# A change to a kernel

A Trainium2 kernel in Tile for eight cores. Each change is traced through the code before it is run; then its result is given, and at the end why.

## The inputs

From the reference program:

~~~python
D_MODEL = 1024
BATCH = 1
SEQ = 512
DEPTH = 1
HEAD_DIM = 64
H_FOX = 8
H_DSA = 8
W_FOX = H_FOX * HEAD_DIM
W_DSA = H_DSA * HEAD_DIM
MIX_WIDTH = W_FOX + W_DSA
H_IDX = 8
D_IDX = 64
TOPK_MAX = 256
Q_BLOCK = 128
EPS = 1e-6
IN_WIDTHS = (
    W_FOX, W_FOX, W_FOX,
    H_FOX,
    W_FOX,
    W_DSA, W_DSA, W_DSA,
    H_IDX * D_IDX,
    D_IDX,
    H_IDX,
    W_DSA,
)
N_IN = sum(IN_WIDTHS)
IN_SPLITS = tuple(int(v) for v in np.cumsum(IN_WIDTHS)[:-1])
kernel_name = "hybrid_fox_dsa_adaln_block"
_drawn_inputs = setup_float32
def setup_float32(seed: int = 0) -> dict:
    key = jax.random.key(0)
    ks = jax.random.split(key, 10)
    f32 = jnp.float32
    x = jax.random.normal(ks[0], (BATCH, SEQ, D_MODEL), f32)
    c = jax.random.normal(ks[1], (BATCH, D_MODEL), f32)
    w_mod = jax.random.normal(ks[2], (DEPTH, D_MODEL, 3 * D_MODEL), f32) * (0.5 * D_MODEL ** -0.5)
    b_mod = jax.random.normal(ks[3], (DEPTH, 3 * D_MODEL), f32) * 0.02
    norm_gain = 1.0 + 0.05 * jax.random.normal(ks[4], (DEPTH, D_MODEL), f32)
    w_in = jax.random.normal(ks[5], (DEPTH, D_MODEL, N_IN), f32) * (D_MODEL ** -0.5)
    b_forget = jax.random.normal(ks[6], (DEPTH, H_FOX), f32) * 0.1
    w_out = jax.random.normal(ks[7], (DEPTH, MIX_WIDTH, D_MODEL), f32) * (MIX_WIDTH ** -0.5)
    final_gain = 1.0 + 0.05 * jax.random.normal(ks[8], (D_MODEL,), f32)
    return {"x": x, "c": c, "w_mod": w_mod, "b_mod": b_mod, "norm_gain": norm_gain,
            "w_in": w_in, "b_forget": b_forget, "w_out": w_out, "final_gain": final_gain}
def setup_float32(seed=0):
    import zlib
    import numpy as np
    out = dict(_drawn_inputs(seed))
    spreads = {}
    factors = {'b_mod': 3.366, 'norm_gain': 2.771, 'b_forget': 8.0}
    for name, (base, spread) in spreads.items():
        noise = np.random.default_rng([zlib.crc32(name.encode()), seed]).standard_normal(out[name].shape)
        drawn = base * np.exp(spread * noise) if base else spread * noise
        out[name] = __import__('jax').numpy.asarray(drawn.astype(out[name].dtype))
    for name, factor in factors.items():
        out[name] = (out[name] * factor).astype(out[name].dtype)
    return out
def setup_inputs():
    return {k: jnp.asarray(v).astype(jnp.bfloat16) for k, v in setup_float32(0).items()}
~~~

## The kernel

This version passes the check below. Lines that stand in the diff are not repeated here, as marked.

~~~python
from contextlib import ExitStack
import numpy as np
import ml_dtypes
import concourse.bass as bass
from concourse import mybir
from concourse.masks import make_identity
bf = mybir.dt.bfloat16
f32 = mybir.dt.float32
AF = mybir.ActivationFunctionType
OP = mybir.AluOpType
AX = mybir.AxisListType
EIGHT = ("core_a", "core_b", "hbm")
GROUPS = [list(range(8))]
NEG = -1.0e30
FLOOR = -1.0e29
def input_shard_spec():
    return {
        "x": (None, EIGHT, None),
        "w_mod": (None, None, EIGHT),
        "w_out": (None, EIGHT, None),
    }
O_QA, O_KA, O_VA, O_F, O_GA = 0, 512, 1024, 1536, 1544
O_QB, O_KB, O_VB, O_QI, O_KI, O_WI, O_GB = 2056, 2568, 3080, 3592, 4104, 4168, 4176
def _tables():
    p = np.arange(128)
    sel = np.zeros((128, 2, 4, 8, 16), np.float32)
    for lane in p:
        r = lane % 64
        sel[lane, lane // 64, r // 16, :, r % 16] = 1.0
    r = p % 64
    s = 256 * (p // 64)[:, None] + np.arange(256)[None, :]
    mk = np.zeros((128, 8, 256), np.float32)
    for c in range(8):
        t = 128 * (r // 16) + 16 * c + (r % 16)
        mk[:, c] = np.where(s > t[:, None], NEG, 0.0) + -1e-20 * s
    slope = 2.0 ** (-(np.arange(8) + 1.0))
    al = np.zeros((2, 1040 + 4096), np.float32)
    for h in range(8):
        for b in range(4):
            c = 16 + (h * 4 + b) * 32
            al[:, c : c + 16] = 2.0 ** (-(h + 1.0))
    k = np.arange(512)
    al[0, 1040:] = np.tile(256 * (k // 256), 8)
    al[1, 1040:] = np.tile(k % 256, 8)
    return (
        sel.reshape(128, 1024).astype(ml_dtypes.bfloat16),
# ... lines 47 to 53 stand in the diff
    d_sel = nc.inline_tensor(sel_np, "t_sel")
    d_mk = nc.inline_tensor(mk_np, "t_mk")
    d_al = nc.inline_tensor(al_np, "t_al")
    out = outs[0][0]
    with tc.tile_pool(name="sb", bufs=1) as sb, tc.tile_pool(
        name="ps", bufs=1, space=bass.MemoryType.PSUM
    ) as ps, tc.manual_schedule(), ExitStack() as stack:
        def psum(name, tag="mm", bufs=2, dtype=f32):
            return ps.tile([128, 512], dtype, tag=tag, bufs=bufs, name=name)
        def crit(name):
            return psum(name, "c", 1)
        def big(name):
            return psum(name, "big", 4)
        def sbt(shape, dtype, name, **kw):
            return sb.tile(list(shape), dtype, name=name, **kw)
        NSEM = 14
        used = iter(range(NSEM))
        def send(dst, src, pat, kind, stream, **kw):
            recv = cc.sems[next(used)]
            inc = cc.remote_dma_broadcast_einops(dst, src, remote_sem=recv, **{kind: pat}, **kw)
            cc.wait_inc(recv, inc, acquire=[dst])
        def exchange(dst, src, stream):
            send(dst, src.rearrange("d (s r) -> d s r", s=8), "H d S r -> S d H r", "rearrange", stream)
        def by_owner(ap):
            return ap.rearrange("d (s b i) -> d b s i", s=8, b=4)
        def nat(ap):
            return ap.rearrange("d (b s i) -> d b s i", s=8, b=4)
        xT = [sbt([128, 8, 256], bf, "xT%d" % h) for h in range(2)]
        xN = sbt([128, 8, 512], bf, "xN")
        modA = sbt([128, 8, 7], f32, "modA")
        RfA = sbt([128, 8, 64], f32, "RfA")
        qio = sbt([128, 8, 64], f32, "qio")
        woA = sbt([128, 8, 1024], bf, "woA")
        vbA = sbt([128, 8, 256], bf, "vbA")
        kbA = sbt([66, 8, 512], bf, "kbA")
        qbo = sbt([64, 8, 64], bf, "qbo")
        sgbo = sbt([128, 8, 64], bf, "sgbo")
        yao = sbt([128, 8, 64], bf, "yao")
        oN = sbt([128, 2, 4, 2, 256], bf, "oN")
        shared = [t[:] for t in (*xT, xN, modA, RfA, qio, woA, vbA, kbA, qbo, sgbo, yao, oN)]
        cc = stack.enter_context(tc.collective(replica_groups=GROUPS, shared_outs=shared, sems=NSEM))
# ... lines 95 to 101 stand in the diff
        st = sbt([32, 128], bf, "st")
# ... lines 103 to 108 stand in the diff
        pid = nc.sync.partition_id()
# ... lines 110 to 117 stand in the diff
        nc.scalar.activation(dum[:, 0:1], zz[0:1, 0:1], AF.Tanh)
        ident = sbt([128, 128], bf, "ident")
        make_identity(nc, ident[:])
        pidp = nc.gpsimd.partition_id()
        expo = sbt([128, 2], f32, "expo")
        nc.gpsimd.memset(expo[:, 0:1], -0.5)
        nc.gpsimd.memset(expo[:, 1:2], 0.5)
        i2f = sbt([128, 64], f32, "i2f")
        nc.vector.tensor_tensor(i2f[:], ident[:, 0:64], ident[:, 64:128], OP.add)
        i4 = sbt([128, 32], f32, "i4")
        nc.vector.tensor_reduce(i4[:], ident[:].rearrange("k (c m) -> k m c", c=4), AX.X, OP.add)
        pair = sbt([128, 4, 32], f32, "pair")
        nc.vector.tensor_copy(pair[:], i4[:].unsqueeze(1).broadcast_to([128, 4, 32]))
        c1 = sbt([4, 1], f32, "c1")
        nc.vector.tensor_copy(c1[:], ident[0:4, 2:3])
        c0 = sbt([4, 1], f32, "c0")
        nc.vector.tensor_scalar(c0[:], c1[:], -1.0, 1.0, OP.mult, OP.add)
        tm0 = sbt([128, 512], bf, "tm0")
        nc.gpsimd.memset(tm0[:], 1.0)
        nc.gpsimd.affine_select(
            tm0[:, 0:128], tm0[:, 0:128], pattern=[[1, 128]], compare_op=OP.is_ge, fill=0.0, base=0, channel_multiplier=-1
        )
        causal = sbt([128, 128], bf, "causal")
        nc.gpsimd.memset(causal[:], 0.0)
        nc.gpsimd.affine_select(
            causal[:], causal[:], pattern=[[-1, 128]], compare_op=OP.is_ge, fill=NEG, base=0, channel_multiplier=1
        )
        i2d = sbt([128, 128], f32, "i2d")
        nc.vector.tensor_copy(i2d[:].rearrange("k (a m) -> k a m", a=2), i2f[:].unsqueeze(1).broadcast_to([128, 2, 64]))
        swap = sbt([128, 2, 64], f32, "swap")
        nc.vector.tensor_copy(swap[:, 0, :], ident[:, 64:128])
        nc.vector.tensor_copy(swap[:, 1, :], ident[:, 0:64])
        qz = sbt([66, 16 + 1024], bf, "qz")
        po = [ps.tile([128, 512], f32, tag="o", bufs=1, name="po0")]
        def warm(n, t):
            for _ in range(n):
                nc.tensor.matmul(t[:], zz[:, 0:128], zz[:], start=True, stop=True)
        ptr = psum("ptr", dtype=bf)
        for j in range(4):
            nc.tensor.transpose(ptr[:, 128 * j : 128 * j + 128], xo[:, 128 * j : 128 * j + 128], ident[:])
        ptc = psum("ptc", dtype=bf)
        nc.tensor.transpose(ptc[:, 0:8], stc[:], ident[0:8, 0:8])
        xto = sbt([128, 8, 64], bf, "xto")
        nc.vector.tensor_copy(
            xto[:].rearrange("p (h j) t -> p j h t", h=2),
            ptr[:].rearrange("p (j h t) -> p j h t", j=4, h=2),
        )
        send(xT[0][:], xto[:, 0:4, :].rearrange("p k t -> p (k t)"), "R p f -> S p R f", "repeat", "x")
        cT = sbt([128, 8], f32, "cT")
        nc.vector.tensor_copy(cT[:], ptc[:, 0:8])
        th = sbt([128, 8], f32, "th")
        nc.scalar.activation(th[:], cT[:], AF.Tanh, scale=0.5)
        sq = sbt([128, 512], bf, "sq")
        ssq = sbt([128, 1], f32, "ssq")
        nc.scalar.activation(sq[:], xo[:], AF.Square, accum_out=ssq[:])
        caf = sbt([128, 8], f32, "caf")
        nc.vector.scalar_tensor_tensor(caf[:], th[:], 1.0, cT[:], OP.add, OP.mult)
        ca = sbt([128, 8, 2], bf, "ca")
# ... lines 176 to 182 stand in the diff
        nc.vector.tensor_scalar(ms[:], pss[:, 0:1], 1.0 / 1024, 1e-6, OP.mult, OP.add)
        st2 = sbt([128, 2], f32, "st2")
        nc.gpsimd.tensor_tensor(st2[:], ms[:].broadcast_to([128, 2]), expo[:], OP.pow)
        warm(WARM0, po[0])
        mod = sbt([128, 7], f32, "mod")
        nc.vector.memset(mod[:], 0.0)
        ivh = sbt([64, 1], bf, "ivh")
        nc.vector.tensor_copy(ivh[:], st2[0:64, 1:2])
        nc.vector.tensor_copy(mod[0:64, 3:7], ivh[:].broadcast_to([64, 4]))
        nc.vector.tensor_tensor(mod[0:64, 4:5], st2[0:64, 1:2], ivh[:], OP.subtract)
        xn = sbt([128, 512], bf, "xn")
        nc.vector.tensor_scalar(xn[:], xo[:], st2[:, 0:1], None, OP.mult)
        pm = psum("pmod")
        for j in range(3):
            for k in range(8):
                nc.tensor.matmul(
                    pm[:, 2 * j : 2 * j + 2], wm[:, k, 128 * j : 128 * j + 128], ca[:, k, :], start=k == 0, stop=k == 7
                )
        nc.vector.tensor_reduce(mod[:, 0:3], pm[:, 0:6].rearrange("p (j l) -> p j l", l=2), AX.X, OP.add)
        send(modA[:], mod[:], "R p f -> S p R f", "repeat", "m")
        send(xT[1][:], xto[:, 4:8, :].rearrange("p k t -> p (k t)"), "R p f -> S p R f", "repeat", "x")
        pso = crit("pso")
        nc.tensor.matmul(pso[:, 0:64], st2[0:64, 0:1].broadcast_to([64, 128]), i2f[0:64, :], start=True, stop=True)
        sto = sbt([128, 64], f32, "sto")
# ... lines 207 to 226 stand in the diff
        fg = sbt([128, 256], bf, "fg")
# ... lines 228 to 243 stand in the diff
        b4 = sbt([4, 136], bf, "b4")
        xR = sbt([128, 8, 512], bf, "xR")
        xTo = sbt([128, 8, 64], bf, "xTo")
        p1 = crit("p1")
        def xk(k):
            return xT[k // 4][:, :, 64 * (k % 4) : 64 * (k % 4) + 64]
        def heads(ap):
            return ap.rearrange("p (r t) -> p r t", r=8)
        def modulate(k, eng):
            src, dst = xN[:, :, 64 * k : 64 * k + 64], heads(xR[:, k, :])
            if eng is nc.scalar:
# ... lines 255 to 269 stand in the diff
        def fold(t, c, d):
            nc.vector.tensor_copy(bh[:, c:d], t[0:4, c:d])
# ... lines 272 to 292 stand in the diff
            if k == 5:
                pbw = psum("pbw")
                for kk in range(8):
                    nc.tensor.matmul(pbw[0:4, 128:136], shl[:, kk, :], Wq[:, kk, 128:136], start=kk == 0, stop=kk == 7)
        nc.scalar.copy(inv4[:], pinv[0:4, :])
        fold(pbi, 0, 128)
        nc.tensor.matmul(p1[:], b4[:, 0:128], inv4[:], start=False, stop=True)
        aw = sbt([128, 8, 8], f32, "aw")
        nc.vector.tensor_tensor(aw[:], Wq[:, :, 128:136], am[:].unsqueeze(2).broadcast_to([128, 8, 8]), OP.mult)
# ... lines 302 to 307 stand in the diff
        nc.gpsimd.tensor_copy(
            invo[:].rearrange("o (b i) -> o b i", i=16),
            inv4[:].rearrange("o (b s i) -> o s b i", s=8, i=16)[:, bass.ds(pidp, 1)].rearrange("o s b i -> o (s b) i"),
        )
        qi = sbt([64, 512], f32, "qi")
        ki = sbt([128, 512], f32, "ki")
        nc.scalar.copy(by_owner(qi[:]), nat(p1[0:64, :]))
        exchange(qio[64:128], qi[:], "qi")
        nc.vector.tensor_tensor(ki[64:128, :], p1[64:128, :], Rf[64:128, :], OP.mult)
        nc.scalar.copy(ki[0:64, :], ki[64:128, :])
        nc.gpsimd.tensor_copy(Wa[0:1, 0, 0:1], qi[0:1, 0:1])
        modulate(0, nc.gpsimd)
        modulate(1, nc.gpsimd)
        load_w(Wa[:, :, 0:64], O_QA)
        load_w(Wa[:, :, 64:128], O_KA)
# ... lines 323 to 330 stand in the diff
        nc.sync.dma_start(out=selt[:], in_=d_sel[:, :])
        nc.sync.dma_start(out=qz[64:66, :], in_=d_al[:, 0:1040])
        nc.sync.dma_start(out=kbA[64:66].rearrange("e h t -> e (h t)"), in_=d_al[:, 1040:5136])
        for q in range(4):
            nc.sync.dma_start(
                out=fg[32 * q : 32 * q + 32, :],
                in_=ins["final_gain"][None, 256 * q : 256 * q + 256].broadcast_to([32, 256]),
            )
        pw = psum("pw")
        for e in range(2):
            o = pw[64 * e : 64 * e + 64, 0:4]
            for k in range(8):
# ... lines 343 to 348 stand in the diff
        for p_ in range(4):
            nc.vector.tensor_scalar(Wd[:, p_, :], i2f[:], wown[:, p_ : p_ + 1], None, OP.mult)
        woS = sbt([128, 1024], bf, "woS")
        for h in range(2):
            pg = psum("pg")
            for j in range(4):
                nc.tensor.matmul(
                    pg[:, 128 * j : 128 * j + 128], gb16[:, 4 * h + j : 4 * h + j + 1].broadcast_to([128, 128]), ident[:],
                    start=True, stop=True,
                )
            gr = sbt([128, 512], bf, "gr", bufs=2)
            nc.scalar.copy(gr[:], pg[:])
# ... lines 361 to 366 stand in the diff
        rel = sbt([128, 4, 512], f32, "rel")
        tiles = {}
        order = (2, 0, 3, 1)
        for p_ in order:
            t = tiles[p_] = big("sc")
            u = slice(64 * (p_ // 2), 64 * (p_ // 2) + 64)
            nc.tensor.matmul(
                t[:], qio[u, 2 * p_ : 2 * p_ + 2, :].rearrange("d h r -> d (h r)"), ki[u, :], start=True, stop=True
            )
        psc = crit("psc")
        for i, p_ in enumerate(order):
            if i % 2:
                nc.scalar.activation(rel[:, p_, :], tiles[p_][:], AF.Relu)
            else:
                nc.vector.tensor_scalar(rel[:, p_, :], tiles[p_][:], 0.0, None, OP.max)
            for f in range(2):
                nc.tensor.matmul(
                    psc[64 * f : 64 * f + 64, 0:256], Wd[:, p_, :], rel[:, p_, 256 * f : 256 * f + 256],
                    start=i == 0, stop=i == 3,
# ... lines 386 to 391 stand in the diff
        wk = sbt([128, 256], f32, "wk")
        state = dict(cur=sc, i=0)
        def rounds(n):
            for _ in range(n):
                i = state["i"]
                nc.vector.max(vals[:, 8 * i : 8 * i + 8], state["cur"][:])
                if i < 15:
                    nc.vector.match_replace(wk[:], vals[:, 8 * i : 8 * i + 8], state["cur"][:], 2 * NEG)
                    state["cur"] = wk
                state["i"] = i + 1
        def proj(w, name):
            t = psum(name)
            for k in range(8):
                nc.tensor.matmul(t[:], w[:, k, :], xR[:, k, :], start=k == 0, stop=k == 7)
# ... lines 406 to 439 stand in the diff
            t = big("fs")
# ... lines 441 to 456 stand in the diff
        send(kbA[0:64], kb[64:128], "R p f -> S p R f", "repeat", "kb")
        qb = sbt([64, 512], bf, "qb")
        nc.scalar.mul(by_owner(qb[:]), nat(p3[0:64, :]), 0.125)
        exchange(qbo[:], qb[:], "qb")
        nc.gpsimd.tensor_copy(
            qz[0:64, 16:1040].rearrange("d (hb i) -> d hb i", i=32)[:, :, 0:16],
            qbo[:].rearrange("d h (b i) -> d (h b) i", i=16),
        )
        ptA = sbt([128, 4, 512], bf, "ptA")
        fx = {}
        def fox1(b):
            n = 128 * (b + 1)
            lg = sbt([128, 512], f32, "lg", bufs=2)
            nm = sbt([128, 1], f32, "nm", bufs=2)
            nc.vector.tensor_tensor_reduce(lg[:, 0:n], fs[b][:, 0:n], bcu[:, 0:n], 1.0, NEG, OP.add, OP.max, nm[:])
            nmn = sbt([128, 1], f32, "nmn", bufs=2)
            nc.scalar.mul(nmn[:], nm[:], -1.0)
            pb = sbt([128, 512], bf, "pb", bufs=4)
            rs = sbt([128, 1], f32, "rs", bufs=4)
            nc.scalar.activation(pb[:, 0:n], lg[:, 0:n], AF.Exp, bias=nmn[:], accum_out=rs[:])
            fx[b] = pb, rs
        def fox2(b):
            pb, rs = fx[b]
            rc = sbt([128, 1], f32, "rc", bufs=4)
            nc.vector.reciprocal(rc[:], rs[:])
            dg = sbt([128, 128], bf, "dg", bufs=4)
            if b < 2:
                nc.gpsimd.tensor_scalar(dg[:], ident[:], rc[:], None, OP.mult)
            else:
                nc.scalar.activation(dg[:], ident[:], AF.Copy, scale=rc[:])
            fx[b] = pb, dg
        def fox3(b):
            n = 128 * (b + 1)
            pb, dg = fx[b]
            pt = psum("pt")
            for j in range(b + 1):
                nc.tensor.matmul(
                    pt[:, 128 * j : 128 * j + 128], pb[:, 128 * j : 128 * j + 128], dg[:], start=True, stop=True
# ... lines 495 to 510 stand in the diff
        nc.scalar.mul(g2[:], p4[:], 0.5)
# ... lines 512 to 522 stand in the diff
            t = big("dl")
            for e in range(2):
                for p_ in range(4):
                    h = 2 * p_ + e
                    q0 = 16 + (h * 4 + b) * 32 - 16 * e
                    nc.tensor.matmul(
                        t[32 * p_ : 32 * p_ + 32, 0:n], qz[:, q0 : q0 + 32], kbA[:, h, 0:n],
# ... lines 530 to 550 stand in the diff
            n = 128 * (b + 1)
            t = dl[b]
            s0, s1 = selt[:, 128 * b : 128 * b + 128], selt[:, 512 + 128 * b : 640 + 128 * b]
            m = min(n, 256)
            nc.tensor.matmul(t[:, 0:m], s0, m_[:, 0:m], start=False, stop=n <= 256)
            if n > 256:
                nc.tensor.matmul(t[:, 256:n], s1, m_[:, 0 : n - 256], start=False, stop=True)
        def dsa_exp(b):
            n = 128 * (b + 1)
            t = dl[b]
            nm = sbt([128, 1], f32, "nmB", bufs=4)
            nc.vector.tensor_reduce(nm[:], t[:, 0:n], AX.X, OP.max, negate=True)
            pb = sbt([128, 512], bf, "pbB", bufs=4)
            rs = sbt([128, 1], f32, "rsB", bufs=4)
            nc.scalar.activation(pb[:, 0:n], t[:, 0:n], AF.Exp, bias=nm[:], accum_out=rs[:])
            dx[b] = pb, rs
        def dsa_diag(b):
            pb, rs = dx[b]
            rc = sbt([128, 1], f32, "rcB", bufs=4)
            nc.vector.reciprocal(rc[:], rs[:])
            dg = sbt([128, 128], bf, "dgB", bufs=4)
            nc.vector.tensor_scalar(dg[:], ident[:], rc[:], None, OP.mult)
            dx[b] = pb, dg
        def dsa_t(b, j0=0, j1=None):
            pb, dg = dx[b]
            pt = big("ptb") if j0 else psum("ptb")
            for j in range(j0, j1 or b + 1):
                nc.tensor.matmul(
                    pt[:, 128 * j : 128 * j + 128], pb[:, 128 * j : 128 * j + 128], dg[:], start=True, stop=True
                )
            return pt
        def dsa_put(b, pt, j0, j1, act):
            dst = ptB[:, j0:j1, :, b, :]
            src = pt[:, 128 * j0 : 128 * j1].rearrange("p (j h i) -> p j h i", h=8, i=16)
            if act:
                nc.scalar.copy(dst, src)
            else:
                nc.vector.tensor_copy(dst, src)
        nc.scalar.copy(yao[64:128, 0::2, :], yao[0:64, 1::2, :])
        po.append(crit("po1"))
        for g in range(2):
            for k in range(2):
                for h in range(4):
                    nc.tensor.matmul(
                        po[g][32 * h : 32 * h + 32, 128 * k : 128 * k + 128],
                        xTo[:, 2 * h + k, 32 * g : 32 * g + 32], ident[:],
                        start=k == 0, stop=False, tile_position=(0, 32 * h),
                    )
        def out_proj(g, y, w0, last):
            for p_ in range(4):
                for h in range(4):
                    nc.tensor.matmul(
                        po[g][32 * h : 32 * h + 32, 0:256], y(p_), woA[:, w0 + p_, 256 * h : 256 * h + 256],
                        start=False, stop=last and p_ == 3, tile_position=(0, 32 * h),
                    )
        dsa_mask(0, mb0)
        rounds(16 - state["i"])
        dsa_exp(0)
        psw = psum("psw")
        nc.tensor.matmul(psw[:, 0:128], swap[:].rearrange("p a b -> p (a b)"), vals[:, ::-1], start=True, stop=True)
        out_proj(0, lambda p_: yao[:, 2 * p_, 0:32], 0, False)
        mg = sbt([128, 128], f32, "mg")
        nc.vector.scalar_tensor_tensor(mg[:], vals[:], FLOOR, psw[:, 0:128], OP.max, OP.max)
        thr = sbt([128, 1], f32, "thr")
        nc.vector.tensor_reduce(thr[:], mg[:], AX.X, OP.min)
        mb = sbt([128, 256], bf, "mb")
        nc.vector.tensor_scalar(mb[:], sc[:], thr[:], NEG, OP.is_lt, OP.mult)
# ... lines 618 to 628 stand in the diff
            py = big("py")
            for p_ in range(4):
                for e in range(2):
                    h = 2 * p_ + e
                    nj = 2 * g + 2
                    for j in range(nj):
                        b0 = max(j, 2 * g)
                        nc.tensor.matmul(
                            py[64 * e : 64 * e + 64, 32 * p_ + 16 * (b0 - 2 * g) : 32 * p_ + 32],
                            vbA[:, h, 64 * j : 64 * j + 64],
                            ptB[:, j, h, b0 : 2 * g + 2, :].rearrange("p b i -> p (b i)"),
                            start=j == 0, stop=j == nj - 1,
                        )
            yb = sbt([128, 4, 32], bf, "yb", bufs=2)
            nc.vector.tensor_tensor(
                yb[:], py[:, 0:128].rearrange("p (a r) -> p a r", a=4), sgbo[:, 0::2, 32 * g : 32 * g + 32], OP.mult
            )
            return yb
        fin = {}
        def finish_a(g):
            sq2 = sbt([128, 256], bf, "sq2", bufs=2)
            ssq2 = sbt([128, 1], f32, "ssq2", bufs=2)
            nc.scalar.activation(sq2[:], po[g][:, 0:256], AF.Square, accum_out=ssq2[:])
            pss2 = psum("pss2")
            nc.tensor.matmul(pss2[:, 0:1], pair[:].rearrange("k a r -> k (a r)"), ssq2[:], start=True, stop=True)
            fin[g] = pss2
        def finish_b(g):
            ms2 = sbt([128, 1], f32, "ms2", bufs=2)
            nc.vector.tensor_scalar(ms2[:], fin[g][:, 0:1], 1.0 / 1024, 1e-6, OP.mult, OP.add)
            rstd2 = sbt([128, 1], f32, "rstd2", bufs=2)
            nc.gpsimd.tensor_tensor(rstd2[:], ms2[:], expo[:, 0:1], OP.pow)
            on = sbt([128, 256], bf, "on", bufs=2)
            nc.vector.scalar_tensor_tensor(on[:], po[g][:, 0:256], rstd2[:], fg[:], OP.mult, OP.mult)
            send(oN[:, g], on[:], "R (h b i) f -> S (R i) h b f", "repeat", "o%d" % g, sizes=dict(h=4, b=2, i=16))
        def store(g):
            for b in range(2):
                eng = nc.sync if b == 0 else nc.scalar
                r0 = 256 * g + 128 * b
                eng.dma_start(out=out[r0 : r0 + 128, :].rearrange("p (h f) -> p h f", h=4), in_=oN[:, g, :, b, :])
        pt1 = dsa_t(1)
        dsa_put(1, pt1, 0, 2, True)
        pt2 = dsa_t(2)
        dsa_put(2, pt2, 0, 3, False)
        yb0 = attend(0)
        pt3 = dsa_t(3, 0, 2), dsa_t(3, 2, 4)
        out_proj(0, lambda p_: yb0[:, p_, :], 4, True)
        dsa_put(3, pt3[0], 0, 2, True)
        dsa_put(3, pt3[1], 2, 4, False)
        yb1 = attend(1)
        finish_a(0)
        out_proj(1, lambda p_: yb1[:, p_, :], 4, True)
        finish_b(0)
        finish_a(1)
        finish_b(1)
        store(0)
        store(1)
~~~

## The check

Each version is built for the chip and then run in the instruction-level simulator with its race detector on. The run must end, and the outputs must be finite and agree with the reference within bounds. A version can fail by a data race, a semaphore race, a deadlock, NaN or inf, wrong values, a read of memory that it has not written, or a refusal by the build. The simulator fills memory that was never written with NaN and refuses most reads of bytes that still belong to an earlier tile. Tile gives a tile its slot at its first write; tiles of one tag take their slots in the order in which the code first writes them, while other ready work may be reordered; a deadlock over slots is found when the kernel is built.

## Change 1, to the kernel above

~~~diff
--- before.py
+++ after.py
@@ -47,7 +47,7 @@
         mk.reshape(128, 2048),
         al.astype(ml_dtypes.bfloat16),
     )
-WARM0, WARM1 = 3, 5
+WARM0, WARM1 = 1, 4
 def kernel(tc, ins, outs):
     nc = tc.nc
     sel_np, mk_np, al_np = _tables()
@@ -95,7 +95,8 @@
         wi = ins["w_in"][0].rearrange("(k p) n -> p k n", p=128)
         Wq = sbt([128, 8, 136], bf, "Wq")
         Wa = sbt([128, 8, 128], bf, "Wa")
-        Wv = sbt([128, 8, 129], bf, "Wv")
+        Wv = sbt([128, 8, 128], bf, "Wv")
+        wf = sbt([128, 8, 1], bf, "wf")
         Wb = sbt([128, 8, 256], bf, "Wb")
         xo = sbt([128, 512], bf, "xo")
         stc = sbt([8, 128], bf, "stc")
@@ -103,6 +104,8 @@
         wm = sbt([128, 8, 384], bf, "wm")
         nc.sync.dma_start(out=xo[0:64, :], in_=ins["x"][0][:, 0:512])
         nc.scalar.dma_start(out=xo[64:128, :], in_=ins["x"][0][:, 512:1024])
+        nc.scalar.dma_start(out=st[0:8, :], in_=ins["norm_gain"][0].rearrange("(k p) -> k p", p=128))
+        nc.scalar.dma_start(out=st[8:32, :], in_=ins["b_mod"][0].rearrange("(k p) -> k p", p=128))
         nc.sync.dma_start(out=stc[:], in_=ins["c"][0].rearrange("(k p) -> k p", p=128))
         nc.sync.dma_start(out=wm[:], in_=ins["w_mod"][0].rearrange("(k p) n -> p k n", p=128))
         nc.sync.dma_start(out=Wq[:, :, 64:128], in_=wi[:, :, O_KI : O_KI + 64])
@@ -110,8 +113,6 @@
         def load_w(dst, off, n=64):
             nc.sync.dma_start(out=dst, in_=wi[:, :, bass.ds(pid * n + off, n)])
         load_w(Wq[:, :, 0:64], O_QI)
-        nc.sync.dma_start(out=st[0:8, :], in_=ins["norm_gain"][0].rearrange("(k p) -> k p", p=128))
-        nc.sync.dma_start(out=st[8:32, :], in_=ins["b_mod"][0].rearrange("(k p) -> k p", p=128))
         zz = sbt([128, 512], bf, "zz")
         nc.vector.memset(zz[:], 0.0)
         dum = sbt([1, 4], f32, "dum")
@@ -176,7 +177,7 @@
         nc.vector.tensor_copy(ca[:, :, 0], caf[:])
         nc.vector.tensor_tensor(ca[:, :, 1], caf[:], ca[:, :, 0], OP.subtract)
         nc.vector.memset(qz[0:64], 0.0)
-        warm(2, po[0])
+        warm(1, po[0])
         pss = crit("pss")
         nc.tensor.matmul(pss[:, 0:1], i2d[:], ssq[:], start=True, stop=True)
         ms = sbt([128, 1], f32, "ms")
@@ -207,20 +208,15 @@
         nc.vector.tensor_copy(sto[:], pso[:, 0:64])
         Rf = RfA[:].rearrange("p r t -> p (r t)")
         send(RfA[:], sto[:], "R p t -> S p R t", "repeat", "st")
+        pst = psum("pst", dtype=bf)
+        nc.tensor.transpose(pst[:, 0:32], st[:], ident[0:32, 0:32])
         ptn = psum("ptn", dtype=bf)
         for j in range(4):
             nc.tensor.transpose(ptn[:, 128 * j : 128 * j + 128], xn[:, 128 * j : 128 * j + 128], ident[:])
-        pst = psum("pst", dtype=bf)
-        nc.tensor.transpose(pst[:, 0:32], st[:], ident[0:32, 0:32])
         stT = sbt([128, 32], f32, "stT")
         nc.vector.tensor_copy(stT[:], pst[:, 0:32])
         opb = sbt([128, 8], f32, "opb")
         nc.vector.tensor_scalar(opb[:], stT[:, 16:24], 1.0, None, OP.add)
-        xnto = sbt([128, 8, 64], bf, "xnto")
-        nc.vector.tensor_copy(
-            xnto[:].rearrange("p (h j) t -> p j h t", h=2),
-            ptn[:].rearrange("p (j h t) -> p j h t", j=4, h=2),
-        )
         mk = sbt([128, 256], f32, "mk")
         selt = sbt([128, 1024], bf, "selt")
         wo = sbt([128, 1024], bf, "wo")
@@ -228,16 +224,21 @@
         bfg = sbt([128, 1], bf, "bfg")
         nc.vector.tensor_copy(Wq[0:1, 0, 128:129], sto[0:1, 0:1])
         nc.sync.dma_start(out=Wq[:, :, 128:136], in_=wi[:, :, O_WI : O_WI + 8])
-        send(xN[:], xnto[:].rearrange("p k t -> p (k t)"), "R p f -> S p R f", "repeat", "xn")
+        load_w(wf[:], O_F, n=1)
+        nc.sync.dma_start(out=bfg[:], in_=ins["b_forget"][:, bass.ds(pid, 1)].broadcast_to([128, 1]))
         warm(WARM1, po[0])
         modc = sbt([128, 24], f32, "modc")
         nc.vector.tensor_scalar(modc[:].rearrange("p (r j) -> p r j", j=3), modA[:, :, 0:3], 0.5, None, OP.mult)
         am = sbt([128, 8], f32, "am")
         nc.vector.tensor_tensor(am[:], modc[:, 8:16], opb[:], OP.add)
         nc.vector.tensor_tensor(am[:], am[:], stT[:, 0:8], OP.mult)
+        sh = sbt([128, 8], f32, "sh")
+        nc.vector.tensor_tensor(sh[:], modc[:, 0:8], stT[:, 8:16], OP.add)
         modb = sbt([64, 8, 4], bf, "modb")
-        sh = sbt([128, 8], f32, "sh")
+        nc.vector.tensor_copy(modb[:], modA[0:64, :, 3:7])
         shl = sbt([128, 8, 4], bf, "shl")
+        nc.vector.tensor_copy(shl[:, :, 0:3], sh[:].unsqueeze(2).broadcast_to([128, 8, 3]))
+        nc.vector.tensor_tensor(shl[:, :, 3], sh[:], shl[:, :, 0], OP.subtract)
         WH = sbt([128, 8, 136], bf, "WH")
         WL = sbt([128, 8, 136], bf, "WL")
         inv4 = sbt([4, 512], bf, "inv4")
@@ -255,15 +256,6 @@
                 eng.activation(dst, src, AF.Identity, scale=am[:, k : k + 1], bias=sh[:, k : k + 1])
             else:
                 eng.tensor_scalar(dst, src, am[:, k : k + 1], sh[:, k : k + 1], OP.mult, OP.add)
-        for h in range(2):
-            xTf = xT[h][:].rearrange("p r f -> p (r f)").rearrange("p (b e k q i) -> p e q b k i", b=4, e=2, k=4, q=4)
-            nc.gpsimd.tensor_copy(
-                xTo[:, 4 * h : 4 * h + 4, :].rearrange("p k (b i) -> p b k i", i=16),
-                xTf[:, bass.ds(pidp // 4, 1), bass.ds(pidp % 4, 1)].rearrange("p e q b k i -> p (e q b) k i"),
-            )
-        nc.vector.tensor_tensor(sh[:], modc[:, 0:8], stT[:, 8:16], OP.add)
-        nc.vector.tensor_copy(modb[:], modA[0:64, :, 3:7])
-        nc.vector.tensor_copy(shl[:, :, 0:3], sh[:].unsqueeze(2).broadcast_to([128, 8, 3]))
         bh = sbt([4, 136], bf, "bh")
         bd = sbt([4, 136], f32, "bd")
         bh0 = sbt([4, 136], f32, "bh0")
@@ -272,21 +264,34 @@
             nc.vector.tensor_scalar(bh0[:, c:d], bh[:, c:d], c0[:], None, OP.mult)
             nc.vector.tensor_tensor(bd[:, c:d], t[0:4, c:d], bh[:, c:d], OP.subtract)
             nc.vector.scalar_tensor_tensor(b4[:, c:d], bd[:, c:d], c1[:], bh0[:, c:d], OP.mult, OP.add)
+        pinv = psum("pinv")
+        for r in range(8):
+            nc.tensor.matmul(
+                pinv[0:4, 64 * r : 64 * r + 64], modb[:, r, :], ident[0:64, 0:64], start=True, stop=True
+            )
         for k in range(8):
             nc.scalar.activation(WH[:, k, 0:128], Wq[:, k, 0:128], AF.Copy, scale=am[:, k : k + 1])
             nc.vector.scalar_tensor_tensor(
                 WL[:, k, 0:128], Wq[:, k, 0:128], am[:, k : k + 1], WH[:, k, 0:128], OP.mult, OP.subtract
             )
-            if k == 1:
-                nc.vector.tensor_tensor(shl[:, :, 3], sh[:], shl[:, :, 0], OP.subtract)
+            if k == 0:
+                xnto = sbt([128, 8, 64], bf, "xnto")
+                nc.vector.tensor_copy(
+                    xnto[:].rearrange("p (h j) t -> p j h t", h=2),
+                    ptn[:].rearrange("p (j h t) -> p j h t", j=4, h=2),
+                )
+            if k == 0:
+                send(xN[:], xnto[:].rearrange("p k t -> p (k t)"), "R p f -> S p R f", "repeat", "xn")
             nc.tensor.matmul(p1[:], WH[:, k, 0:128], xk(k), start=k == 0, stop=False)
             nc.tensor.matmul(p1[:], WL[:, k, 0:128], xk(k), start=False, stop=False)
+            if k == 0:
+                for h in range(2):
+                    xTf = xT[h][:].rearrange("p r f -> p (r f)").rearrange("p (b e k q i) -> p e q b k i", b=4, e=2, k=4, q=4)
+                    nc.gpsimd.tensor_copy(
+                        xTo[:, 4 * h : 4 * h + 4, :].rearrange("p k (b i) -> p b k i", i=16),
+                        xTf[:, bass.ds(pidp // 4, 1), bass.ds(pidp % 4, 1)].rearrange("p e q b k i -> p (e q b) k i"),
+                    )
             if k == 1:
-                pinv = psum("pinv")
-                for r in range(8):
-                    nc.tensor.matmul(
-                        pinv[0:4, 64 * r : 64 * r + 64], modb[:, r, :], ident[0:64, 0:64], start=True, stop=True
-                    )
                 pbi = psum("pbi")
                 for kk in range(8):
                     nc.tensor.matmul(pbi[0:4, 0:128], shl[:, kk, :], Wq[:, kk, 0:128], start=kk == 0, stop=kk == 7)
@@ -302,6 +307,8 @@
         nc.vector.tensor_copy(WH[:, :, 128:136], aw[:])
         nc.vector.tensor_tensor(WL[:, :, 128:136], aw[:], WH[:, :, 128:136], OP.subtract)
         fold(pbw, 128, 136)
+        wfs = sbt([128, 8], bf, "wfs")
+        nc.vector.tensor_tensor(wfs[:], wf[:, :, 0], am[:], OP.mult)
         gb16 = sbt([128, 8], bf, "gb16")
         nc.vector.tensor_tensor(gb16[:], modc[:, 16:24], stT[:, 24:32], OP.add)
         invo = sbt([4, 64], bf, "invo")
@@ -323,8 +330,6 @@
         nc.sync.dma_start(out=mk[:], in_=d_mk[:, bass.ds(pid * 256, 256)])
         load_w(Wv[:, :, 0:64], O_VA)
         load_w(Wv[:, :, 64:128], O_VB)
-        load_w(Wv[:, :, 128:129], O_F, n=1)
-        nc.sync.dma_start(out=bfg[:], in_=ins["b_forget"][:, bass.ds(pid, 1)].broadcast_to([128, 1]))
         nc.sync.dma_start(out=wo[:], in_=ins["w_out"][0])
         for i, o in enumerate([O_QB, O_KB, O_GA, O_GB]):
             load_w(Wb[:, :, 64 * i : 64 * i + 64], o)
@@ -343,6 +348,15 @@
                 nc.tensor.matmul(o, xTo[:, k, :], WH[:, k, 128 + e : 136 : 2], start=k == 0, stop=False)
                 nc.tensor.matmul(o, xTo[:, k, :], WL[:, k, 128 + e : 136 : 2], start=False, stop=False)
             nc.tensor.matmul(o, invo[:], b4[:, 128 + e : 136 : 2], start=False, stop=True)
+        pf = psum("pf")
+        for t4 in range(4):
+            for k in range(8):
+                nc.tensor.matmul(
+                    pf[:, t4 : t4 + 1], xN[:, 2 * t4 : 2 * t4 + 2, 64 * k : 64 * k + 64], wfs[:, k : k + 1],
+                    start=k == 0, stop=k == 7,
+                )
+        for k in range(8):
+            nc.tensor.matmul(pf[:, 4:6], wf[:, k, :].broadcast_to([128, 128]), shl[:, k, 2:4], start=k == 0, stop=k == 7)
         wown = sbt([128, 4], f32, "wown")
         nc.vector.tensor_copy(wown[:], pw[:, 0:4])
         Wd = sbt([128, 4, 64], f32, "Wd")
@@ -361,6 +375,11 @@
             nc.gpsimd.tensor_tensor(woS[:, 512 * h : 512 * h + 512], gr[:], wo[:, 512 * h : 512 * h + 512], OP.mult)
         send(woA[:], woS[:], "R p f -> S p R f", "repeat", "wo")
         nc.vector.tensor_copy(qio[0:64, 0:4, :], qio[64:128, 0:4, :])
+        fb = sbt([128, 1], f32, "fb")
+        nc.vector.tensor_reduce(fb[:], pf[:, 4:6], AX.X, OP.add)
+        nc.vector.tensor_tensor(fb[:], fb[:], bfg[:], OP.add)
+        z = sbt([128, 4], f32, "z")
+        nc.vector.tensor_scalar(z[:], pf[:, 0:4], fb[:], None, OP.add)
         modulate(2, nc.scalar)
         for k in range(3, 8):
             modulate(k, nc.vector)
@@ -386,6 +405,18 @@
                 )
         mb0 = sbt([128, 128], bf, "mb0")
         nc.vector.tensor_scalar(mb0[:], mk[:, 0:128], FLOOR, NEG, OP.is_lt, OP.mult)
+        az = sbt([128, 4], f32, "az")
+        nc.scalar.activation(az[:], z[:], AF.Abs)
+        nc.scalar.activation(az[:], az[:], AF.Exp, scale=-1.0)
+        nc.scalar.activation(az[:], az[:], AF.Ln, bias=1.0)
+        rz = sbt([128, 4], f32, "rz")
+        nc.scalar.activation(rz[:], z[:], AF.Relu, scale=-1.0)
+        nlf = sbt([128, 4], f32, "nlf")
+        nc.gpsimd.tensor_tensor(nlf[:], az[:], rz[:], OP.add)
+        nlb = sbt([128, 2, 4], bf, "nlb")
+        nc.gpsimd.tensor_copy(nlb[:, 0, :], nlf[:])
+        nc.gpsimd.tensor_tensor(nlb[:, 1, :], nlf[:], nlb[:, 0, :], OP.subtract)
+        nc.scalar.activation(dum[:, 1:2], zz[0:1, 0:1], AF.Exp)
         sc = sbt([128, 256], f32, "sc")
         nc.vector.tensor_tensor(sc[:], psc[:, 0:256], mk[:], OP.add)
         vals = sbt([128, 128], f32, "vals")
@@ -406,34 +437,30 @@
             return t
         va = sbt([128, 4, 64], bf, "va")
         vb = sbt([128, 4, 64], bf, "vb")
-        z = sbt([128, 4], f32, "z")
         for t4 in range(4):
             pv = psum("pv")
             for k in range(8):
                 nc.tensor.matmul(
-                    pv[:, 0:129], xR[:, k, 128 * t4 : 128 * t4 + 128], Wv[:, k, :], start=k == 0, stop=k == 7
-                )
-            nc.scalar.activation(z[:, t4 : t4 + 1], pv[:, 128:129], AF.Identity, bias=bfg[:])
+                    pv[:, 0:128], xR[:, k, 128 * t4 : 128 * t4 + 128], Wv[:, k, :], start=k == 0, stop=k == 7
+                )
             nc.scalar.copy(va[:, t4, :], pv[:, 0:64])
             nc.scalar.copy(vb[:, t4, :], pv[:, 64:128])
-        az = sbt([128, 4], f32, "az")
-        nc.scalar.activation(az[:], z[:], AF.Abs)
-        nc.scalar.activation(az[:], az[:], AF.Exp, scale=-1.0)
-        nc.scalar.activation(az[:], az[:], AF.Ln, bias=1.0)
-        rz = sbt([128, 4], f32, "rz")
-        nc.scalar.activation(rz[:], z[:], AF.Relu, scale=-1.0)
-        nlf = sbt([128, 4], f32, "nlf")
-        nc.gpsimd.tensor_tensor(nlf[:], az[:], rz[:], OP.add)
-        nlb = sbt([128, 2, 4], bf, "nlb")
-        nc.gpsimd.tensor_copy(nlb[:, 0, :], nlf[:])
-        nc.gpsimd.tensor_tensor(nlb[:, 1, :], nlf[:], nlb[:, 0, :], OP.subtract)
-        nc.scalar.activation(dum[:, 1:2], zz[0:1, 0:1], AF.Exp)
         send(vbA[:], vb[:].rearrange("p a d -> p (a d)"), "R p f -> S p R f", "repeat", "vb")
         p2 = proj(Wa, "p2")
         qa = sbt([64, 512], bf, "qa")
         ka = sbt([64, 512], bf, "ka")
         nc.scalar.copy(ka[:], p2[64:128, :])
         nc.scalar.mul(qa[:], p2[0:64, :], 0.125)
+        pcu = psum("pcu")
+        for i in range(4):
+            n = 512 - 128 * i
+            for e in range(2):
+                nc.tensor.matmul(
+                    pcu[:, 128 * i : 512], nlb[:, e, i : i + 1].broadcast_to([128, 128]), tm0[:, 0:n],
+                    start=i == 0 and e == 0, stop=i == 3 and e == 1,
+                )
+        bcu = sbt([128, 512], f32, "bcu")
+        nc.scalar.copy(bcu[:], pcu[:])
         fs = []
         for b in range(4):
             n = 128 * (b + 1)
@@ -441,16 +468,6 @@
             nc.tensor.matmul(t[:, 0:n], qa[:, 128 * b : 128 * b + 128], ka[:, 0:n], start=True, stop=False)
             nc.tensor.matmul(t[:, n - 128 : n], ident[:], causal[:], start=False, stop=True)
             fs.append(t)
-        pcu = psum("pcu")
-        for i in range(4):
-            n = 512 - 128 * i
-            for e in range(2):
-                nc.tensor.matmul(
-                    pcu[:, 128 * i : 512], nlb[:, e, i : i + 1].broadcast_to([128, 128]), tm0[:, 0:n],
-                    start=i == 0 and e == 0, stop=i == 3 and e == 1,
-                )
-        bcu = sbt([128, 512], f32, "bcu")
-        nc.scalar.copy(bcu[:], pcu[:])
         p3 = proj(Wb[:, :, 0:128], "p3")
         kb = sbt([128, 512], bf, "kb")
         nc.scalar.copy(kb[64:128], p3[64:128, :])
@@ -495,16 +512,18 @@
                 )
             nc.scalar.copy(ptA[:, 0 : b + 1, 128 * b : 128 * b + 128], pt[:, 0:n].rearrange("p (j q) -> p j q", q=128))
         p4 = proj(Wb[:, :, 128:256], "p4")
-        rounds(9)
+        rounds(7)
         fox1(0)
-        rounds(1)
         fox1(1)
         rounds(1)
         fox1(2)
+        fox1(3)
+        rounds(1)
         fox2(0)
+        fox2(1)
         rounds(1)
-        fox1(3)
-        fox2(1)
+        fox2(2)
+        fox2(3)
         g2 = sbt([128, 512], f32, "g2")
         g1 = sbt([128, 512], f32, "g1")
         sg = sbt([128, 512], bf, "sg")
@@ -512,11 +531,23 @@
         nc.scalar.activation(g1[:], p4[:], AF.Tanh, scale=0.5)
         nc.scalar.activation(g1[:], g1[:], AF.Copy, bias=1.0)
         nc.gpsimd.tensor_tensor(by_owner(sg[:]), nat(g1[:]), nat(g2[:]), OP.mult)
+        fox3(0)
+        fox3(1)
+        fox3(2)
+        fox3(3)
         exchange(sgbo[0:64], sg[64:128], "gb")
         rounds(1)
-        fox2(2)
-        rounds(1)
-        fox2(3)
+        pya = psum("pya")
+        for j in range(4):
+            nc.tensor.matmul(
+                pya[0:64, 128 * j : 512], va[:, j, :], ptA[:, j, 128 * j : 512], start=j == 0, stop=j == 3
+            )
+        ye = sbt([64, 512], f32, "ye")
+        nc.scalar.copy(by_owner(ye[:]), nat(pya[0:64, :]))
+        ya = sbt([64, 512], bf, "ya")
+        nc.gpsimd.tensor_tensor(ya[:], ye[:], sg[0:64], OP.mult)
+        exchange(yao[0:64], ya[:], "ya")
+        nc.scalar.copy(sgbo[64:128, 0::2, :], sgbo[0:64, 1::2, :])
         dl = []
         for b in range(4):
             n = 128 * (b + 1)
@@ -530,21 +561,6 @@
                         start=e == 0, stop=False, tile_position=(0, 32 * p_),
                     )
             dl.append(t)
-        fox3(0)
-        fox3(1)
-        fox3(2)
-        fox3(3)
-        pya = psum("pya")
-        for j in range(4):
-            nc.tensor.matmul(
-                pya[0:64, 128 * j : 512], va[:, j, :], ptA[:, j, 128 * j : 512], start=j == 0, stop=j == 3
-            )
-        ye = sbt([64, 512], f32, "ye")
-        nc.scalar.copy(by_owner(ye[:]), nat(pya[0:64, :]))
-        ya = sbt([64, 512], bf, "ya")
-        nc.gpsimd.tensor_tensor(ya[:], ye[:], sg[0:64], OP.mult)
-        exchange(yao[0:64], ya[:], "ya")
-        nc.scalar.copy(sgbo[64:128, 0::2, :], sgbo[0:64, 1::2, :])
         dx = {}
         ptB = sbt([128, 4, 8, 4, 16], bf, "ptB")
         def dsa_mask(b, m_):
@@ -618,11 +634,11 @@
         for b in range(1, 4):
             dsa_mask(b, mb)
         out_proj(1, lambda p_: yao[:, 2 * p_, 32:64], 0, False)
+        for b in range(1, 4):
+            dsa_exp(b)
         dsa_diag(0)
         pt0 = dsa_t(0)
         dsa_put(0, pt0, 0, 1, True)
-        for b in range(1, 4):
-            dsa_exp(b)
         for b in range(1, 4):
             dsa_diag(b)
         def attend(g):
~~~

### Trace

**1. Inventory, in the diff's order.**
- `WARM0, WARM1` become 1, 4, which alters warm matmul counts into `po[0]`.
- `Wv` shrinks from 129 to 128 columns. `wf` [128,8,1] bf16 is new.
- The two `st` DMAs move from the sync queue to the scalar queue, earlier.
- `warm(2, po[0])` becomes `warm(1, po[0])`.
- `pst` is written before `ptn` (tag "mm", 2 slots). `xnto` moves later.
- The `wf` and `bfg` loads come early. `send(xN…)` moves into the k loop.
- `sh`, `modb`, `shl` are written earlier. The `xTo` copies move into k == 0. `pinv` moves before the loop.
- `wfs` [128,8] is new.
- The late loads of the gate column and `bfg` are removed.
- `pf` ("mm") is new, with 40 matmuls. `fb` and a new `z` computation on VectorE are added.
- The `az`/`rz`/`nlf`/`nlb` chain moves before `sc`.
- `pv` loses its column 128. `pcu`/`bcu` move before `fs`.
- Rounds and `fox1`/`fox2` are redistributed. `fox3`, `pya`, `ya` and its exchange move before `dl`.
- `dsa_exp(1..3)` moves ahead of `dsa_diag(0)`.

**2. Early loads.** `st[0:8]` and `st[8:32]` together cover all 32 partitions read by `transpose(pst[:, 0:32], st[:], …)`. Their sources are static input slices, so no `pid` value is needed on the scalar queue. `load_w(wf[:], O_F, n=1)` stands after the definitions of `pid` and `load_w`. Its source `wi[:, :, ds(pid + 1536, 1)]` is [128,8,1], matching `wf`. `bfg` is allocated a few lines before its new DMA. `wf` and `bfg` are each written in full before a reader.

**3. Do fewer warm matmuls leave `po[0]` unwritten?** `po[0]` holds only warm results until the real groups, which begin with `start=k == 0`. No reader consumes the warm data.

**4. "mm" slots up to `pbw`.** First writes run `ptr, ptc, pmod, pst, ptn, pinv, pbi, pbw`.
- `pinv` needs `pst` free. Its reader is the `stT` copy, which precedes it.
- `pbi` (k=1) needs `ptn` free. Its reader `xnto` is on VectorE at k=0, behind only the k=0 `WL`. That `WL` needs `WH` and `am`, nothing from `pbi`.
- `pbw` (k=5) needs `pinv` or `pbi` free, whose readers are `nc.scalar.copy(inv4…)` and `fold(pbi…)` after the loop. TensorE waits at `pbw`. ScalarE goes through the `WH` scalings for k=0..7 without any TensorE result written after `pinv`, then copies `inv4`. That frees a slot, so there is no cycle.

**5. Can the later xN send form a cycle across cores?** The send now follows `am`, `sh`, `modb` and `shl` on VectorE, hence the arrival of `modA`. Each core issues `send(modA…)` before any of that, from its own `pm` and `st2`. The `xT` and `RfA` sends also precede it. No core needs another's xN to send m. The first reads of `xN` are in `modulate(0, nc.gpsimd)` and `pf`, both after `cc.wait_inc(recv, inc, acquire=[dst])` for xN.

**6. Semaphore count.** `used` yields in written order: x, m, x, st, xn, qi, wo, vb, kb, qb, gb, ya, o0, o1. That is 14, equal to `NSEM = 14`, each used once. The order is identical on every core, and `gb` still precedes `ya`.

**7. Moved modulation values.** `sh` reads `modc[:, 0:8]` and `stT[:, 8:16]`, both written. `shl[:, :, 0:3]` is written before `shl[:, :, 3]` reads column 0. `pinv` uses `modb`, written before it. `xTo` reads both `xT` halves, whose sends and waits precede the loop; its first reader is `pw`, much later.

**8. The new gate matmuls.** For t4=0,k=0 the stationary operand is `xN[:, 0:2, 0:64]`: 128 partitions by 2×64 = 128 columns, against moving `wfs[:, 0:1]`, output `pf[:, 0:1]`. For t4=2 it is ranks 4,5; for t4=3,k=7 it is `xN[:, 6:8, 448:512]`. `heads` maps rank r, token t to 64r+t, so ranks 2·t4 and 2·t4+1 are tokens 128·t4..128·t4+127, the same column layout as the old `z`. Is a two-level stationary pattern legal? It has partition dim 0 and two free dims (step 512, count 2; step 1, count 64), within the 4-D operand layout that the Trainium skill's SBUF page describes. The other printed stationary operands are flat; whether the builder demands a flat one is not shown, so a small risk remains.

**9. Accumulation bits in `pf`.** Column groups 0, 1, 2, 3 and 4:6 share one bank, and each begins with `start=k == 0`. The Trainium skill's PSUM page says that such a matmul clears bits over the bank, not data. Each group issues all eight k before the next begins, so no open group loses its bits. Columns 0..5 are all written before `fb` and `z` read them.

**10. Values.** The old gate was Σ(xN·am+sh)·w+b. The new one is Σ xN·(am·w) + Σ sh·w + b. `wfs` supplies the first. `shl[:, k, 2:4]` holds bf16(sh) and sh−bf16(sh) against `wf` broadcast to 128 columns, and `tensor_reduce(fb[:], pf[:, 4:6], AX.X, OP.add)` joins them. `fb` then adds `bfg`. The rounding of `wfs` to bf16 replaces the rounding of `xR` to bf16, a similar error size. The algebra agrees.

**11. Does `pf` deadlock against the `pg` tiles?** The order is `pw, pf, pg(h=0), pg(h=1)`. `pg(0)` needs `pw` free, whose reader `wown` stands before. `pg(1)` needs `pf` or `pg(0)` free. `pf`'s readers are written after the `pg` loop, but `gr` on ScalarE reads `pg(0)` immediately. On the stricter reading, where `pg(1)` takes `pf`'s slot, VectorE must pass `Wd` and the `qio` copy first. That copy waits for the qi exchange, issued before `pw` on every core and fed by `p1`. Neither needs `pg(1)`. The edge from TensorE to VectorE is forward only, and the shape matches step 4. It closes.

**12. Gate chain.** `z` is written on VectorE, then Abs, Exp, Ln and Relu on ScalarE, then `nlf` and `nlb` on GpSimd, all in SBUF. `nlb` precedes `pcu`. The `rel` and `psc` work does not depend on it. GpSimd touches no PSUM here.

**13. `pv`, `p2`, `pcu`, `p3`.** `pv[:, 0:128]` matches the 128 columns of `Wv`, both loaded by two 64-column DMAs. Readers of each "mm" tile precede the need two tiles on: `p3` takes over from `p2` after `ka` and `qa`, and `p4` from `pcu` after `bcu`.

**14. Rounds and fox order.** Rounds run 7+1+1+1+1 = 11, then `rounds(16 - state["i"])` runs 5, giving 16 and indices 0..15. All of `vals` is filled before `psw` reads it. `fox1(2)` reuses the `lg` slot of `fox1(0)` once its Exp runs, which waits only for that block's own results. `pb`, `rs`, `rc`, `dg` have four slots for four blocks. Each `fox2(b)` follows `fox1(b)`, and each `fox3(b)` follows `fox2(b)`. `fox3(0)` takes the slot after `p3`, and `fox3(1)` after `p4`, whose `g2` and `g1` reads precede it on ScalarE.

**15. `pya` before `dl`.** All four `ptA` blocks are copied before `pya`; its blocks with column ≥ 128·j are exactly those written. `sg` precedes `ya`. `dl` takes the four "big" slots from `fs`, whose `fox1` readers all stand earlier. The ScalarE wait for `sgbo` depends on peers' gb sends, fed by `p4` and not by `dl`.

**16. Tail.** `dsa_exp(1..3)` reads `dl` after its masks. `nmB`, `pbB`, `rsB` have four slots. `dsa_diag(0)` only needs `dx[0]` from `dsa_exp(0)`. `pt0` follows `psw`, already read by `mg`. SBUF growth is tens of bytes.

**17. Weighing.** No certain fault was found. The riskiest new access is `pf` held across the two `pg` tiles, closed by `fb` and `z` depending on nothing from `pg(1)`. Next is the two-level stationary `xN` slice, whose size and dimensions fit. The forecast is a pass.

Verdict before the run: it passes the check (chance of passing: 83 in 100).

### Result

The version was refused by the build.

~~~text
AssertionError: matmul: the stationary operand (lhsT) lowers to [[4096, 128], [512, 2], [1, 64]], which must be a [K, M] pattern with exactly one free dimension (got 3 dims including the partition dim); slice or rearrange lhsT so its free dims merge (the compiler back end: "RHS AP can only have one free dimension")
~~~

## Trying a fix

The build refuses the stationary operand of the new gate matmul, `xN[:, 2 * t4 : 2 * t4 + 2, 64 * k : 64 * k + 64]`. A partition of `xN` holds 8 × 512 = 4096 elements, and ranks stand 512 apart. Two ranks of 64 adjacent columns therefore lower to [[4096, 128], [512, 2], [1, 64]]. The last two levels cannot merge, because 64 columns end long before the next rank starts at 512. Step 8 called this form legal. A repair needs one free dimension per stationary operand and tokens 128·t4 to 128·t4+127 down the partitions of column `t4`. One matmul group per rank, into partitions 64·e to 64·e+63, gives both without a copy. `pw` already uses such output halves. The other new stationary operand, `wf[:, k, :].broadcast_to([128, 128])`, is flat.

~~~diff
--- before.py
+++ after.py
@@ -351,9 +351,10 @@
         pf = psum("pf")
         for t4 in range(4):
-            for k in range(8):
-                nc.tensor.matmul(
-                    pf[:, t4 : t4 + 1], xN[:, 2 * t4 : 2 * t4 + 2, 64 * k : 64 * k + 64], wfs[:, k : k + 1],
-                    start=k == 0, stop=k == 7,
-                )
+            for e in range(2):
+                for k in range(8):
+                    nc.tensor.matmul(
+                        pf[64 * e : 64 * e + 64, t4 : t4 + 1], xN[:, 2 * t4 + e, 64 * k : 64 * k + 64], wfs[:, k : k + 1],
+                        start=k == 0, stop=k == 7,
+                    )
         for k in range(8):
             nc.tensor.matmul(pf[:, 4:6], wf[:, k, :].broadcast_to([128, 128]), shl[:, k, 2:4], start=k == 0, stop=k == 7)
~~~

Each stationary slice becomes [[4096, 128], [1, 64]], and rank 2·t4+e lands at partitions 64·e onward, so `z` keeps its token order. Matmuls into `pf` rise from 40 to 72. Each group ends before the next starts, and a clear reaches only finished columns of its own quadrants. The build stopped early, so a fault in the moved slots, exchanges or rounding could still be hidden; none is visible in the printed code. Chance of passing: 85 in 100.

The patched version passed the check.

The run confirms that one flat slice per rank is accepted and that the outputs agree with the reference within bounds; the patched version was not run on a chip. The patch cures the fault and keeps the early gate computed from `xN`. It gives up the full 128-column stationary slice: 64 matmuls replace 32 in the four token columns. Copying each pair of rank slices into one contiguous tile first would be another place to mend; it was not tried.

## Why change 1 failed

The deciding rule is the builder's, stated in its message: the free dimensions of a matmul's stationary operand have to merge into one. Before the change the gate was column 128 of `Wv`, on the moving side, and the stationary operand was `xR[:, k, 128 * t4 : 128 * t4 + 128]`. There `heads` had already laid the tokens of neighbouring ranks side by side, so the operand was flat.

On a chip. The build refuses this version, so no program exists and nothing reaches a chip.

The trace in hindsight. Step 8 went wrong. It derived the right steps and counts, then accepted them because they fit "the 4-D operand layout". That layout is the general encoding of an operand; it does not say what a matmul accepts as its stationary side. The step noted that "the other printed stationary operands are flat" and left "a small risk", and step 17 repeated that "size and dimensions fit".

The printed code points the other way. `pair[:].rearrange("k a r -> k (a r)")` and `swap[:].rearrange("p a b -> p (a b)")` flatten contiguous tiles first, while multi-dimensional patterns such as `xk(k)` stand on the moving side. Asking whether the two ranks' columns can merge would have isolated the operand.

The patched version keeps `pf` ahead of the two `pg` tiles and passes, so the order that step 11 examined builds and runs.

To carry over. When a change gives a matmul a new stationary operand, write out its lowered steps and counts and check that the free dimensions merge into one; a slice of two outer indices with a gap between them does not, although the moving side may carry such a pattern.
